# A change to a kernel

A Trainium2 kernel in raw Bass. Each change is traced through the code before it is run; then its result is given, and at the end why.

## The inputs

From the reference program:

~~~python
D_MODEL = 1024
BATCH = 1
SEQ = 512
DEPTH = 1
HEAD_DIM = 64
GRID_W = 64
NA_HEADS = 8
NA_KH = 8
NA_KW = 16
DIL_CONFIGS = ((128, 1), (512, 4), (2048, 16))
DIL_HEADS_PER_GROUP = 4
DIL_HEADS = DIL_HEADS_PER_GROUP * len(DIL_CONFIGS)
DIL_QBLOCK = 64
ROT_DIM = HEAD_DIM // 4
ROPE_THETA = 500000.0
D_FF = -(-8 * D_MODEL // (3 * 256)) * 256
EPS = 1e-6
NEG_INF = -1e30
WA = NA_HEADS * HEAD_DIM
WB = DIL_HEADS * HEAD_DIM
WB_OUT = DIL_HEADS_PER_GROUP * HEAD_DIM
W_IN = 3 * WA + 3 * WB + 2 * D_MODEL
f32 = jnp.float32
DEPTH_2 = 2
CTX_LEN = 256
N_MIXERS = 2
NORM_EPS = 1e-6
ATTN_HEADS = 16
ATTN_KV_HEADS = 4
HEAD_DIM_2 = D_MODEL // ATTN_HEADS
ATTN_GROUP = ATTN_HEADS // ATTN_KV_HEADS
Q_WIDTH = ATTN_HEADS * HEAD_DIM_2
KV_WIDTH = ATTN_KV_HEADS * HEAD_DIM_2
QKV_WIDTH = Q_WIDTH + 2 * KV_WIDTH
AXIS_DIM = HEAD_DIM_2 // 2
ROPE_THETA_2 = 10000.0
Q_BLOCK = 128
HGRN_WIDTH = D_MODEL
HGRN_EXPAND = 128
HGRN_HEADS = HGRN_WIDTH // HGRN_EXPAND
HGRN_DK = HGRN_EXPAND
def setup_inputs(seed=0):
    out = dict(first_inputs(seed))
    for name, value in second_inputs(seed + 1).items():
        if name != "x":
            out[name + "_2"] = value
    return out
def setup_inputs(seed=0):
    import zlib
    import numpy as np
    out = dict(_drawn_inputs(seed))
    spreads = {}
    factors = {'b_ada': 3.108,
     'g_norm1': 8.0,
     'g_norm2': 3.509,
     'b_gate': 8.0,
     'g_qa': 8.0,
     'g_ka': 8.0,
     'g_qb': 8.0,
     'g_kb': 8.0,
     'rpb': 8.0,
     'ctx_2': 4.189,
     'norm_mix_w_2': 3.746,
     'norm_ffn_w_2': 2.685,
     'attn_q_norm_2': 8.0,
     'attn_k_norm_2': 8.0,
     'hgrn_out_norm_2': 24.217}
    for name, (base, spread) in spreads.items():
        noise = np.random.default_rng([zlib.crc32(name.encode()), seed]).standard_normal(out[name].shape)
        drawn = base * np.exp(spread * noise) if base else spread * noise
        out[name] = __import__('jax').numpy.asarray(drawn.astype(out[name].dtype))
    for name, factor in factors.items():
        out[name] = (out[name] * factor).astype(out[name].dtype)
    return out
~~~

## The kernel

This version passes the check below. Parts that the changes do not touch are left out, as marked.

~~~python
from collections import namedtuple
from contextlib import ExitStack
import numpy as np
import concourse.bass as bass
from concourse import mybir
F32 = mybir.dt.float32
F32R = mybir.dt.float32r
BF16 = mybir.dt.bfloat16
U8 = mybir.dt.uint8
ALU = mybir.AluOpType
ACT = mybir.ActivationFunctionType
AX = mybir.AxisListType
NT = 512
NC = 256
TT = NT + NC
# ... lines 16 to 20 left out
USZ = 1024
# ... lines 22 to 25 left out
    ident = np.eye(128, dtype=np.float32)
# ... lines 27 to 59 left out
    mdl = np.zeros((128, 4, 768), np.float32)
# ... lines 61 to 67 left out
    masks = (mdl.reshape(128, 3072).view(np.uint32) >> 16).astype(np.uint16)
    masks = np.ascontiguousarray(masks).view(np.float32)
# ... lines 70 to 73 left out
        lo = (i // b) % 2 == 0
# ... lines 75 to 101 left out
    def __init__(self, ap, free=()):
        self.ap, self.rdy, self.free, self.busy = ap, [], list(free), False
class Ring:
    def __init__(self, aps, free=()):
        self.cells = [Cell(a, free) for a in aps]
        self.n = 0
    def peek(self):
        return self.cells[self.n % len(self.cells)]
    def next(self):
        c = self.cells[self.n % len(self.cells)]
        self.n += 1
        return c
# ... lines 114 to 117 left out
        self.T, self.cell, self.f, self.tok, self.late, self.apart = T, W["r"].next(), W["f"], [], [], []
        self.split, self.bank = 6, None
class Part:
    def __init__(self, c0, T, x, x_rdy, h):
        self.c0, self.T, self.x, self.x_rdy, self.h = c0, T, x, [list(t) for t in x_rdy], h
# ... lines 123 to 125 left out
        self.hi, self.lo, self.rdy, self.free = hi, lo, [], list(free)
Dma = namedtuple("Dma", "queue dst src waits name")
# ... lines 128 to 137 left out
Coef = namedtuple("Coef", "out scale gain t_mod")
Chunk = namedtuple("Chunk", "out terms first last waits t_done")
VCopy = namedtuple("VCopy", "on dst src t_mm t_free t_done")
# ... lines 141 to 151 stand in the diff
GSum = namedtuple("GSum", "s1 s2 hi lo t_in t_add t_free t_hi t_lo")
Resid = namedtuple("Resid", "x src gate n t_mm t_gate t_x t_done")
SiluF = namedtuple("SiluF", "src out t_mm t_free t_done")
# ... lines 155 to 181 left out
        self.eng, self.sems, self.seen = eng, sems, {}
    def wait_ge(self, *toks):
        most = {}
        for name, v in flat(toks):
            most[name] = max(most.get(name, 0), v)
        for name, v in most.items():
            if v > self.seen.get(name, 0):
                self.seen[name] = v
                self.eng.wait_ge(self.sems[name], v)
def build_program(nc, t_in, out):
    plan = []
    count, last = {}, {}
    def put(step):
        plan.append(type(step)(*map(frozen, step)))
    def tick(name, n=1):
        count[name] = count.get(name, 0) + n
        last[name[0]] = (name, count[name])
        return (name, count[name])
# ... lines 200 to 202 left out
    def dma(queue, dst, src, *waits, name=None):
        if name is None:
            name = f"d{len(dma_names)}"
        if name not in dma_names:
# ... lines 207 to 213 stand in the diff
        at = base[0]
        base[0] += (n * size + 31) // 32 * 32
        return place(name, [128, n], dt, at), at
    XL, _ = fixed("XL", 8 * NT)
    XC, XC_at = fixed("XC", 8 * NC)
    HLh, _ = fixed("HLh", 8 * NT, F32R)
    HLl, _ = fixed("HLl", 8 * NT, F32R)
# ... lines 221 to 226 left out
    CONST, _ = fixed("CONST", 640)
    COL, _ = fixed("COL", NCOLS)
    MOD1, _ = fixed("MOD1", 48)
    MOD2, _ = fixed("MOD2", 96)
    MOD3, _ = fixed("MOD3", 96)
    COEF, _ = fixed("COEF", 48)
    SMALL, _ = fixed("SMALL", 16)
    ROPE, _ = fixed("ROPE", 1024)
    LBS, _ = fixed("LBS", 40)
    AR = base[0]
    END = 229344
    ident, ones, bones, perm1, perm2 = (CONST[:, 128 * k:128 * k + 128] for k in range(5))
# ... lines 239 to 245 stand in the diff
    def give(b, *tok):
        b.free = list(flat(tok))
# ... lines 248 to 263 left out
    def getunit(src, rows, cols):
        u = Unit()
        u.key = (src, rows, cols)
        u.nk, u.n = len(rows), sum(n for _, n in cols)
        u.k, u.first_at, u.rel, u.rel_at = len(units), len(plan), None, None
        locate(u)
        shape = lambda t: t[:, 0:u.sz].rearrange("p (k n) -> p k n", k=u.nk)
        u.buf = RAW[u.k % NRAW][:, 0:u.sz]
        u.w, u.hi, u.lo = shape(RAW[u.k % NRAW]), shape(SHI[u.k % NSPL]), shape(SLO[u.k % NSPL])
        u.raw, u.on = f"d_raw{u.k % NRAW}", low_on[0]
        low_n[u.on] += 1
        u.tok = (u.on + "_lo", low_n[u.on])
# ... lines 276 to 284 left out
        u.key, u.nk, u.n = (src, m), 1, USZ
        locate(u)
        u.buf, u.raw = cell.ap, cell.raw
        u.t_free, u.at = list(cell.free), cell.at
# ... lines 289 to 293 left out
    def with_splits(steps):
        at, p = [], 0
# ... lines 296 to 307 left out
        at.sort(key=lambda q: q[0])
        done, n = [], 0
        for i, st in enumerate(steps):
# ... lines 311 to 321 left out
    work = [0.0]
    def arena(specs, free, end=END):
        at, rings = AR, {}
        for name, (n, cols, dt, size) in specs.items():
# ... lines 326 to 361 left out
        for _ in gen:
            pass
    def main_with(bg, main, every):
        for i, _ in enumerate(main, 1):
# ... lines 366 to 378 left out
        for _ in range(n):
# ... lines 380 to 407 left out
        cell.free, cell.at = [t], len(plan)
# ... lines 409 to 414 left out
    def mod(layer, part, k, ctxv=0):
# ... lines 416 to 424 left out
    def coef(layer, part, g, ctxv=0):
        c0 = 8 * (coef_n[0] % 6)
# ... lines 427 to 434 left out
        toks = []
# ... lines 436 to 456 left out
        s.free = [t_add]
        sq.tok = [t_add]
# ... lines 459 to 462 left out
        t_mm, t_ln, t_rs = tick("p_stat"), tick("a_ln"), tick("a_rs")
        out = a if sq.bank is None else b.ap
        put(Rstd(out, [(a, sq.tok)] + [(s.ap[:, 0:sq.T], t) for s, t in sq.apart], b.ap[:, 0:sq.T], b.free, t_mm, t_ln, t_rs))
        for s, _ in sq.apart:
# ... lines 467 to 475 left out
        r.free = [t1]
# ... lines 477 to 480 left out
        s.free = [t2, t3]
        h_rdy[k] = [t2, t3]
    def proj(u, c0, parts):
        toks = []
        for o, h, rdy, t_free in parts:
# ... lines 486 to 496 left out
    def accum(us_of, hid, parts, stats=()):
# ... lines 498 to 552 left out
    def headnorm(sq, bank, src, t_mm, T, gain, W, dst, t_dfree, views=None):
# ... lines 554 to 561 left out
        s.free = [t2]
        give(b2, t3)
        r.free = [t5]
        give(bank, t5)
        return t5
    def roped(n, t_n, T, perm, W, dst, t_dfree, t_rope, dview=None, xview=None):
# ... lines 568 to 574 left out
        n.free = [t9]
        r2.free = [t9]
        return t9
    flipv = [0]
    def vproj(src, c0, ntok, lhs, dst, dtok, dfree):
        ua = [getunit(src, ktiles(4 * a, 4), seg(c0, 256)) for a in range(2)]
        for i in range(ntok):
# ... lines 582 to 597 left out
            on = "a" if flipv[0] else "v"
# ... lines 599 to 602 left out
            yield
    flip = [0]
# ... lines 605 to 651 stand in the diff
                    toks[h].append(t2)
# ... lines 653 to 686 stand in the diff
        n = len(pairs)
        for i in range(n + 4):
            turn, read = 0 <= i - 2 < n, 0 <= i - 3 < n
            if turn:
                shares(pairs[i - 2])
            turns = s2(pairs[i - 2]) if turn else iter(())
            for _ in turns:
# ... lines 694 to 700 stand in the diff
                finish(pairs[i - 3][0], *done)
                if "done" in pairs[i - 3][1]:
                    emitted.add(pairs[i - 3][1]["done"])
# ... lines 704 to 710 left out
    def out_split(o, t_o, src, hi, lo, t_free):
        t1, t2 = tick("a_ohi"), tick("g_olo")
        put(OutSplit(src, hi, lo, t_o, t_free, t1, t2))
        o.free = [t1, t2]
        return [t1, t2]
    def gates(layer, part, ctxv=0):
# ... lines 717 to 725 left out
    def projected(src, cols, srcs):
        if (src, cols) in ready:
# ... lines 728 to 732 left out
        toks = yield from proj(u, 0, [(b.ap[:, 0:T], hh, rdy, b.free) for b, (c0, T, hh, rdy) in zip(bs, srcs)])
# ... lines 734 to 756 left out
    def normed_part(part, st, cf, t_cf, shift, W, hfree, scaled=None):
        W = {"f": scaled or W["f"]}
        rs = rstd(st)
        yield
        late = None
# ... lines 762 to 768 left out
    def turnover(us, wide, hid, accs, others, norm_of, keys, wait):
        side, starts, now = [], [], 0
        st = accs[-1][2]
        st.late, st.split = [st.f.cells.pop() for _ in range(3)], 5
# ... lines 773 to 789 left out
        for n, (part, gate, st) in enumerate(accs):
# ... lines 791 to 796 left out
        parts = others + [p for p, _, _ in accs]
        tiles = []
        for src, cols, ctx in keys:
            u = getunit(src, ktiles(0, 8), cols)
            tiles.append((u, take(), take() if ctx else None))
        done = {}
        for part in parts:
# ... lines 804 to 825 left out
        for (src, cols, ctx), (u, bl, bc) in zip(keys, tiles):
# ... lines 827 to 830 left out
    def joined(lats, ctx=None):
# ... lines 832 to 844 left out
    c_at = END - 3 * 4 * USZ
# ... lines 846 to 863 left out
    t_eps, t_g8 = tick("v_eps", 2), tick("v_g8", 3)
    put(Setup(d_col))
# ... lines 866 to 874 stand in the diff
    obs = [[place(f"ob{n}{j}", [128, NT], F32R, XC_at + (4096, 0)[j] + 2048 * i)[:, :] for i, n in enumerate("hl")]
           for j in range(2)]
    oa = [(oah[:, NT * k:NT * k + NT], oal[:, NT * k:NT * k + NT]) for k in range(4)]
    ob = [tuple(o) for o in obs]
    oa_rdy, ob_rdy = [[] for _ in range(4)], [[] for _ in range(2)]
    MK = W["mk"].cells[0].ap
# ... lines 881 to 883 left out
    for i, c in enumerate(ada_cells + early):
        c.at = 6.5 + 0.01 * i
# ... lines 886 to 892 stand in the diff
    put(Table("natural_log_exp_and_others"))
    first_splits.append(len(plan))
# ... lines 895 to 898 left out
    def v_tiles(k):
        if k % 2 == 0:
            v_tiles.unit = getunit("w_in", ktiles(k, 2), seg(1024, 512))
        u, toks = v_tiles.unit, []
# ... lines 903 to 911 left out
    def started():
        o = COEF[:, 0:8]
        late = None
        def pair(k):
# ... lines 916 to 919 left out
        for k in range(8):
# ... lines 921 to 934 left out
            toks = v_tiles(k)
# ... lines 936 to 938 left out
    toks = started()
    t_first = mod_tok[(0, 15)]
    scores.cells[1].free = st.bank.free
    for c in (W["va"].cells + W["qa"].cells + W["vb"].cells + W["qb"].cells + W["e"].cells):
        c.free = [t_first]
    MK = W["mk"].cells[0].ap.bitcast(BF16)
    d_mask, d_rope = [], []
    for i, (b, t) in enumerate(zip(v_banks, toks)):
        on = "av"[i % 2]
# ... lines 948 to 954 left out
    scores.cells[0].free = [t_first, t_c1]
# ... lines 956 to 958 left out
    va = W["va"].cells[0].ap.rearrange("p (t n) -> p t n", t=4)
    va_tok = []
# ... lines 961 to 995 left out
    mdl = MK.rearrange("p (r n) -> p r n", r=4)
    windows = ((128, 256, 0), (0, 384, 256), (0, 256, 640))
    biases = {}
    def bias_load(n, t_free):
        if n < 24:
            c = W["bi"].next()
            k, h, wide = n % 6 // 2, 2 * (n // 6) + n % 2, windows[n % 6 // 2]
# ... lines 1003 to 1005 left out
    def bias_done(n, tok):
        W["bi"].cells[n % 5].free = [tok]
        bias_load(n + 5, tok)
    for n in range(5):
# ... lines 1010 to 1040 stand in the diff
    vb_tok = []
    v4 = [nc.dram_tensor(f"v4_{g}", [NT, 256], F32, kind="Internal").ap() for g in range(3)]
    v4_tok = {}
    def dl_values(g):
        toks = []
# ... lines 1046 to 1077 left out
                c.free = [c2.free for c2 in W["e"].cells]
        return e2.next()
    def dl_items(j):
# ... lines 1081 to 1087 stand in the diff
                    for g in range(3):
                        q, k = qb_cells[("q", g, j)], qb_cells[("k", g, j)]
                        o = (slice(0, 512), slice(512, 640), slice(640, 768))[g]
# ... lines 1091 to 1109 stand in the diff
            qb_cells[(w_, g, 0)] = W["qb"].cells[2 * g + (w_ == "k")]
    gated = {}
    def gate_proj(m, off, W):
# ... lines 1113 to 1144 left out
    dense += [dl_qk(0, g, w) for g in range(2) for w in "qk"]
    dense += [dl_values(2), dl_qk(0, 2, "q"), dl_turned(2), dl_qk(0, 2, "k")]
    dense += [after("na 3 done"), qb2_cells()]
# ... lines 1148 to 1154 stand in the diff
    def ctx_part(gate):
        return (NT, NC, gate, xc, xc_rdy)
    def merge(W, hid):
        for p in range(4):
            hs = [hid[(2 * p + q) % len(hid)] for q in range(2)]
# ... lines 1160 to 1202 left out
    def ffn(W, hid, li, srcs, accs):
        done = 0
        groups = [list(range(4 * g, min(4 * g + 4, FT))) for g in range(6)]
        pend = []
        def out_of(g):
            tiles = groups[g]
            def us(c0):
                wide = USZ // len(tiles)
# ... lines 1211 to 1244 left out
    blk = all_now()
    W = arena({"hh": (6, 512, F32R, 4), "hl": (6, 512, F32R, 4), "f": (4, 512, F32, 4), "r": (2, 512, F32, 4)}, blk, c_at)
# ... lines 1247 to 1249 left out
    cdump.free = blk
# ... lines 1251 to 1266 left out
        c.free = all_now()
    ctx = Part(NT, NC, xc, xc_rdy, hc)
    def ctx_norm(free):
        one, two = (c.ap for c in W["r"].cells)
        own = {"r": Ring([one[:, 0:256]], free), "f": Ring([two[:, 0:256], two[:, 256:512]], free)}
        st = Stats(NC, own)
# ... lines 1273 to 1279 left out
        for i, _ in enumerate(main):
# ... lines 1281 to 1286 left out
        c.free = all_now()
# ... lines 1288 to 1294 left out
             lambda p, st, f: normed_part(p, st, cf, t_cf, lambda k: (mod(1, 0, k, 0), mtok(1, k)), H2, hfree, f),
             [("qkv", c, True) for c in (*kcols, qcols(0))], 5)
# ... lines 1297 to 1304 stand in the diff
        if ("qkv", cols) in ready:
            (b1, b2), (t1, t2) = ready.pop(("qkv", cols))
# ... lines 1307 to 1338 left out
    v2 = W["v"].cells[0].ap.rearrange("p (t n) -> p t n", t=6)
    v2_tok = []
    kcells = W["k"].cells
    qcell = {}
    def qtile(i):
        qcell[i] = W["q"].next()
# ... lines 1345 to 1374 stand in the diff
    vals = vproj("qkv", 1280, 6, lhs_cat, lambda i: v2[:, i, :], v2_tok, blk)
    def some_of(gen, n):
        for _ in range(n):
# ... lines 1378 to 1400 left out
    def with_ctx(us, layer, part, norm_part, gain, at, keys, wait):
        H2, lats = halves(W), lat_halves()
        ctx = Part(NT, NC, xc, xc_rdy, hc)
# ... lines 1404 to 1411 left out
    W = arena({"hh": (6, TT, F32R, 4), "hl": (6, TT, F32R, 4), "f": (4, TT, F32, 4), "r": (2, 512, F32, 4)}, all_now(), c_at)
    hid = hids(W)
    def with_mask(main):
        for i, _ in enumerate(main):
# ... lines 1416 to 1424 left out
    blk = all_now()
    W = arena({"v": (1, 6 * 256, F32, 4), "xy": (4, 2 * TT, F32, 4), "kk": (2, TT, F32, 4), "q": (2, NT, F32, 4),
               "sg": (2, NT, F32, 4), "t": (2, TT + 1, F32, 4), "ek": (1, TT + 1, F32, 4), "eq": (1, NT, F32, 4),
               "R": (1, 2 * NT, F32, 4), "A": (1, NT, F32, 4), "kt": (1, TT + 1, F32, 4), "S": (4, 128, F32, 4),
               "f": (1, NT, F32, 4), "r": (1, NT, F32, 4), "hh": (2, NT, F32R, 4), "hl": (2, NT, F32R, 4),
               "pe": (4, 8, F32, 4), "de": (4, 8, F32, 4)}, blk)
# ... lines 1431 to 1434 left out
    HM = HMASK.rearrange("p (l n) -> p l n", l=7)
    t_zero = tick("v_zero")
    put(Zero(W["kt"].cells[0].ap[:, 0:1], blk, t_zero))
    H = {}
# ... lines 1439 to 1443 left out
        bs, toks = yield from projected("hin", seg(2048 + 1024 * d + 128 * h, 128), cat)
# ... lines 1445 to 1449 left out
        for b, t, (c0, T, _, _) in zip(bs, toks, cat):
# ... lines 1451 to 1479 left out
        bs, toks = yield from projected("hin", seg(128 * h, 128), cat[:1])
# ... lines 1481 to 1484 left out
        q.rdy = [t]
# ... lines 1486 to 1491 left out
        bs, toks = yield from projected("hin", seg(1024 + 128 * h, 128), cat[:1])
# ... lines 1493 to 1498 left out
        s.rdy = [t_s]
# ... lines 1500 to 1577 left out
    def hlevels(h, At, a_tok):
        q = H[("q", h)]
        cells = [H[(h, d)][0] for d in range(2)]
        done = {}
        def left(lv):
            b = 1 << lv
            n = NT // (2 * b)
            R = W["R"].next()
# ... lines 1586 to 1624 left out
    def hhead(h):
# ... lines 1626 to 1634 left out
        R = W["R"].next()
        t = tick("g_diag")
        put(DiagK(R.ap[:, 0:NT], kf.ap[:, 0:NT], kb.ap[:, 0:NT], [kf.rdy, kb.rdy], R.free, t))
        kf.free = [kf.rdy, t]
        kb.free = [kb.rdy, t]
# ... lines 1640 to 1649 left out
        R.free = [t1]
# ... lines 1651 to 1711 left out
    def hwo(h0, stats=()):
# ... lines 1713 to 1724 left out
        c.rdy = []
# ... lines 1726 to 1748 left out
    W = arena({"hh": (6, NT, F32R, 4), "hl": (6, NT, F32R, 4), "f": (4, NT, F32, 4), "r": (2, 512, F32, 4)}, all_now())
# ... lines 1750 to 1764 left out
    with ExitStack() as ctx:
        S = {}
        for n in [*count, "a_hi", "g_lo", "v_lo", *(f"d_raw{i}" for i in range(NRAW))]:
            S[n] = ctx.enter_context(nc.semaphore("s_" + n))
        block = ctx.enter_context(nc.Block())
# ... lines 1770 to 1784 left out
        def _(eng):
# ... lines 1786 to 1795 left out
            def split(st):
# ... lines 1797 to 1802 left out
            def rstd_(st):
# ... lines 1804 to 1806 left out
                eng.activation(st.acc, st.acc, ACT.Exp, scale=-0.5).then_inc(S["a_rs"], 1)
            def norm_a(st):
                a.wait_ge(st.t_done, st.t_bias, st.t_hfree)
                eng.activation(st.hi, st.out, ACT.Identity, bias=st.bias).then_inc(S["a_nhi"], 1)
            def vcopy(st):
                if st.on == "a":
                    a.wait_ge(st.t_mm, st.t_free)
                    eng.activation(st.dst, st.src, ACT.Copy).then_inc(S["a_vcopy"], 1)
# ... lines 1815 to 1817 left out
            def hnorm(st):
                a.wait_ge(st.t_mm, st.t_rfree, t_eps)
                eng.activation(st.r, st.bank, ACT.Ln, scale=1.0 / 64, bias=eps).then_inc(S["a_hln"], 1)
# ... lines 1821 to 1831 stand in the diff
                    eng.activation(st.p, st.bank[:, 0:128 * len(st.blocks)], ACT.Copy).then_inc(S["a_flip"], 1)
            def share(st):
                a.wait_ge(st.t_rec, st.t_dfree, d_const)
# ... lines 1835 to 1841 stand in the diff
            def gate(st):
                a.wait_ge(st.t_mm, st.t_free)
                eng.activation(st.out, st.src, ACT.Sigmoid, bias=st.bias).then_inc(S["a_gate"], 1)
            def gsum(st):
                a.wait_ge(st.t_add, st.t_free)
                eng.activation(st.hi, st.s1, ACT.Copy).then_inc(S["a_ghi"], 1)
# ... lines 1848 to 1850 left out
            def up(st):
                a.wait_ge(st.t_mul, st.t_free)
                eng.activation(st.hi, st.f, ACT.Copy).then_inc(S["a_uhi"], 1)
            def lowerb(st):
                a.wait_ge(("v_lb", 3))
                eng.activation(LB[:, 1:3, :], LB[:, 1:3, :], ACT.Exp).then_inc(S["a_lb"], 1)
# ... lines 1857 to 1877 left out
            def scan_k(st):
                a.wait_ge(st.t_in, st.t_free)
                if st.back == 0:
                    for i in st.tiles:
                        at = slice(128 * i, 128 * i + 128)
                        eng.activation(st.ek[:, at], st.y[:, at], ACT.Exp, scale=-1.0,
                                       bias=st.pend[:, i:i + 1]).then_inc(S["a_eke"], 1)
                else:
                    eng.activation(st.ek[:, 128:TT], st.y[:, 128:TT], ACT.Exp).then_inc(S["a_eke"], 1)
            def scan_q(st):
# ... lines 1888 to 1890 left out
                else:
                    for i in range(4):
                        at = slice(128 * i, 128 * i + 128)
                        eng.activation(st.eq[:, at], st.x[:, at], ACT.Exp, scale=-1.0,
                                       bias=st.pend[:, i:i + 1]).then_inc(S["a_eqe"], 1)
# ... lines 1896 to 1974 left out
        def _(eng):
# ... lines 1976 to 2003 left out
            def coef_(st):
                v.wait_ge(st.t_mod)
                eng.scalar_tensor_tensor(out=st.out, in0=st.scale, scalar=1.0, in1=st.gain, op0=ALU.add,
                                         op1=ALU.mult).then_inc(S["v_coef"], 1)
            def vcopy(st):
                if st.on == "v":
                    v.wait_ge(st.t_mm, st.t_free)
                    eng.tensor_copy(st.dst, st.src).then_inc(S["v_vcopy"], 1)
            def hnorm(st):
# ... lines 2013 to 2017 left out
                eng.scalar_tensor_tensor(out=d, in0=s, scalar=st.gain, in1=r, op0=ALU.mult,
                                         op1=ALU.mult).then_inc(S["v_head"], 1)
            def hrope(st):
# ... lines 2021 to 2035 stand in the diff
                    eng.tensor_copy(st.p, st.bank[:, 0:128 * len(st.blocks)]).then_inc(S["v_flip"], 1)
            def share(st):
                v.wait_ge(st.t_exp)
# ... lines 2039 to 2045 stand in the diff
            def gsum(st):
                v.wait_ge(st.t_in)
                eng.tensor_tensor(st.s1, st.s1, st.s2, ALU.add).then_inc(S["v_gsum"], 1)
                v.wait_ge(st.t_hi, st.t_add, st.t_free)
                eng.tensor_tensor(st.lo, st.s1, st.hi.bitcast(F32), ALU.subtract).then_inc(S["v_glo"], 1)
            def resid(st):
                v.wait_ge(st.t_mm, st.t_gate, st.t_x)
                eng.scalar_tensor_tensor(out=st.x, in0=st.src, scalar=st.gate, in1=st.x, op0=ALU.mult,
                                         op1=ALU.add).then_inc(S["v_res"], 1)
            def up(st):
                v.wait_ge(st.t_mm, st.t_silu)
                eng.tensor_tensor(st.f, st.f, st.src, ALU.mult).then_inc(S["v_up"], 1)
                v.wait_ge(st.t_hi, st.t_mul, st.t_free)
                eng.tensor_tensor(st.lo, st.f, st.hi.bitcast(F32), ALU.subtract).then_inc(S["v_ulo"], 1)
# ... lines 2060 to 2143 left out
        def _(eng):
# ... lines 2145 to 2161 left out
            def hnorm(st):
                p.wait_ge(st.t_sq, st.t_bank, d_const)
                eng.matmul(st.bank, bones, st.sq, start=True, stop=True).then_inc(S["p_head"], 1)
            def hrope(st):
                p.wait_ge(st.t_x, st.t_bank)
# ... lines 2167 to 2179 stand in the diff
                    i = eng.transpose(st.bank[:, 128 * j:128 * j + 128], e, ident)
# ... lines 2181 to 2192 stand in the diff
                for i in range(4):
                    s = slice(128 * i, 128 * i + 128)
                    x = eng.matmul(st.bank[:, s], st.r[:, s], st.q[:, s], start=True, stop=True)
                x.then_inc(S["p_diag"], 1)
            def scan_t(st):
                p.wait_ge(st.t_in, st.t_bank)
# ... lines 2199 to 2204 left out
            def scan_s(st):
                p.wait_ge(st.t_in, st.t_bank)
# ... lines 2207 to 2230 left out
def small_columns(x):
# ... lines 2232 to 2234 left out
    parts = {
# ... lines 2236 to 2244 left out
def bias_windows(rpb):
# ... lines 2246 to 2250 left out
    parts = []
# ... lines 2252 to 2272 left out
        _, rows, cols = u.key
# ... lines 2274 to 2288 left out
def arrays_of(inputs, units):
# ... lines 2290 to 2298 left out
    arrays["k_w"][:w.size] = w
    return {"in_" + k: np.ascontiguousarray(v) for k, v in arrays.items()}
# ... lines 2301 to 2307 stand in the diff
    return np.ascontiguousarray(y.T).reshape(1, 512, 1024)
~~~

## The check

Each version is built for the chip and then run in the instruction-level simulator with its race detector on. The run must end, and the outputs must be finite and agree with the reference within bounds. A version can fail by a data race, a semaphore race, a deadlock, NaN or inf, wrong values, a read of memory that it has not written, or a refusal by the build. The simulator fills memory that was never written with NaN and refuses most reads of bytes that still belong to an earlier tile.

## Change 1, to the kernel above

~~~diff
--- before.py
+++ after.py
@@ -141,11 +141,12 @@
 HSq = namedtuple("HSq", "src out t_mm t_free t_done")
 HNorm = namedtuple("HNorm", "sq bank n r src dst dview rview gain t_sq t_bank t_mm t_rfree t_ln t_rs t_dfree t_done")
 HRope = namedtuple("HRope", "perm x bank r2 sin cos dst dview xview t_x t_bank t_mm t_r2free t_rope t_sin t_cos t_dfree t_done")
-Score = namedtuple("Score", "mms ps e m mask t_q t_ps t_mm t_efree t_mfree t_mask t_max t_exp")
+Score = namedtuple("Score", "tiles t_q t_ps t_mm t_efree t_max t_exp")
+ScoreTile = namedtuple("ScoreTile", "mms ps e m mask t_mask t_mfree")
 Flip = namedtuple("Flip", "blocks bank p on t_exp t_bank t_mm t_pfree t_done")
 Share = namedtuple("Share", "m dg t_exp t_rec t_dfree t_done")
-Pv = namedtuple("Pv", "p nk bank values dg t_p t_v t_dg t_bank t_mm")
-OutNorm = namedtuple("OutNorm", "bank o t_mm t_free t_rb t_done")
+Pv = namedtuple("Pv", "tiles p bank values dg t_p t_v t_dg t_bank t_mm")
+OutNorm = namedtuple("OutNorm", "bank o n t_mm t_free t_rb t_done")
 OutSplit = namedtuple("OutSplit", "src hi lo t_in t_free t_hi t_lo")
 Gate = namedtuple("Gate", "src out bias t_mm t_free t_done")
 GMul = namedtuple("GMul", "sg src t_mm t_sg t_done")
@@ -207,7 +208,7 @@
             dma_names.append(name)
         put(Dma(queue, dst, src, list(waits), name))
         return tick(name, 16)
-    base = [16512]
+    base = [4224]
     def place(name, shape, dt, at):
         return nc.alloc_sbuf_tensor_at(name, shape, dt, offset=at)
     def fixed(name, n, dt=F32, size=4):
@@ -239,7 +240,7 @@
     MODS = (MOD1, MOD2, MOD3)
     PS = nc.alloc_psum_tensor("PS", [128, 8 * 512], F32)
     banks = [Cell(PS[:, 512 * i:512 * i + 512]) for i in range(8)]
-    scores = Ring([PS[:, 0:768], PS[:, 1024:1792]])
+    scores = Ring([PS[:, 0:1024], PS[:, 1024:2048]])
     free_banks = [4, 5, 6, 7]
     def take():
         return banks[free_banks.pop(0)]
@@ -605,47 +606,51 @@
     def attention(items, W, finish):
         st, exps, dgs = {}, {}, {}
         def s1(pair):
-            mms, t_q, used = [], [], []
+            sizes, t_q, used, tiles = pair[0]["sizes"], [], [], []
+            n = len(sizes)
             for it in pair:
-                mm, t = it["scores"]()
-                work[0] += 2 * sum(at.stop - at.start for at, _, _ in mm)
-                mms.append(mm)
+                mms, t = it["scores"]()
+                work[0] += 2 * sum(sizes)
                 t_q += t
-                used.append((it["e"](), W["m"].next(), scores.next()))
-            n = pair[0]["n"]
-            masks, t_mask = zip(*(it.get("mask", (None, None)) for it in pair))
-            t_mm, t_max, t_exp = tick("p_score", 2), tick("v_max", 2), tick("a_exp", 2)
-            put(Score(mms, [ps.ap[:, 0:n] for _, _, ps in used], [e.ap[:, 0:n] for e, _, _ in used],
-                      [m.ap for _, m, _ in used], masks, t_q, [ps.free for _, _, ps in used], t_mm,
-                      [e.free for e, _, _ in used], [m.free for _, m, _ in used], t_mask, t_max, t_exp))
-            for h, (it, (e, m, ps)) in enumerate(zip(pair, used)):
-                one = lambda t: (t[0], t[1] - 1 + h)
-                ps.free = [one(t_max) if masks[h] else one(t_exp)]
-                if "masked" in it:
-                    it["masked"](one(t_max))
-                st[id(it)] = (e, one(t_exp))
-                exps[id(it)] = (m, one(t_exp))
+                used.append((mms, it["e"](), scores.next()))
+            t_mm, t_max, t_exp = tick("p_score", 2), tick("v_max", 2 * n), tick("a_exp", 2 * n)
+            one = lambda t, i, h: (t[0], t[1] - 2 * n + 1 + n * h + i)
+            t_efree = [e.free for _, e, _ in used]
+            t_ps = [ps.free for _, _, ps in used]
+            for it, (_, e, ps) in zip(pair, used):
+                st[id(it)], exps[id(it)] = (e, []), []
+            for h, (it, (mms, e, ps)) in enumerate(zip(pair, used)):
+                for i, size in enumerate(sizes):
+                    m, (mask, t_mask) = W["m"].next(), it["mask"](i)
+                    c0, at = it["at"][i], sum(sizes[0:i])
+                    tiles.append(ScoreTile(mms[i], ps.ap[:, c0:c0 + size], e.ap[:, at:at + size], m.ap, mask, t_mask, m.free))
+                    ps.free = [one(t_exp if mask is None else t_max, i, h)]
+                    st[id(it)][1].append(one(t_exp, i, h))
+                    exps[id(it)].append((m, one(t_exp, i, h)))
+            put(Score(tiles, t_q, t_ps, t_mm, t_efree, t_max, t_exp))
+            for i in range(n):
+                for h, it in enumerate(pair):
+                    it["masked"](i, one(t_max, i, h))
+            for it in pair:
                 it["scored_by"](t_mm)
         def s2(pair):
             es, t_es = zip(*(st[id(it)] for it in pair))
-            nk = pair[0]["n"] // 128
-            wide = W["pt"].peek().ap.shape[1] >= 2 * pair[0]["n"]
-            cells = [W["pt"].next()] * 2 if wide else [W["pt"].next(), W["pt"].next()]
-            at = (0, nk) if wide else (0, 0)
+            sizes = pair[0]["sizes"]
+            nk = sum(sizes) // 128
+            tile_of = [i for i, size in enumerate(sizes) for _ in range(size // 128)]
+            p = W["pt"].next()
             blocks = [(h, j) for h in range(2) for j in range(nk)]
-            step = 4 if wide else 3
             toks = [[], []]
-            for n0 in range(0, 2 * nk, step):
-                part = blocks[n0:n0 + step]
+            for n0 in range(0, 2 * nk, 4):
+                part = blocks[n0:n0 + 4]
                 hs = sorted({h for h, _ in part})
                 b = take()
                 flip[0] ^= 1
                 on = "a" if flip[0] else "v"
                 work[0] += 256 * len(part)
                 t_mm, t2 = tick("p_flip"), tick(on + "_flip")
-                p, (h0, j0) = cells[hs[0]], part[0]
-                dst = p.ap[:, 128 * (at[h0] + j0):128 * (at[h0] + j0 + len(part))]
-                put(Flip([es[h].ap[:, 128 * j:128 * j + 128] for h, j in part], b.ap, dst, on, [t_es[h] for h in hs],
+                dst = p.ap[:, 128 * n0:128 * (n0 + len(part))]
+                put(Flip([es[h].ap[:, 128 * j:128 * j + 128] for h, j in part], b.ap, dst, on, [t_es[h][tile_of[j]] for h, j in part],
                          b.free, t_mm, p.free, t2))
                 give(b, t2)
                 for h in hs:
@@ -653,34 +658,34 @@
                     es[h].free = [t_mm]
                 yield
             for h, it in enumerate(pair):
-                st[id(it)] = (cells[h], at[h], toks[h])
+                st[id(it)] = (p, h * nk, toks[h])
         def shares(pair):
             d, toks = W["dg"].next(), []
             for h, it in enumerate(pair):
-                m, t_exp = exps.pop(id(it))
-                t_rec, t = tick("v_rec"), tick("a_share")
-                put(Share(m.ap, d.ap[:, 64 * h:64 * h + 64], t_exp, t_rec, d.free, t))
-                m.free = [t]
-                toks.append(t)
+                for i, (m, t_exp) in enumerate(exps.pop(id(it))):
+                    t_rec, t = tick("v_rec"), tick("a_share")
+                    put(Share(m.ap, d.ap[:, 128 * i + 64 * h:128 * i + 64 * h + 64], t_exp, t_rec, d.free, t))
+                    m.free = [t]
+                    toks.append(t)
             d.rdy = toks
             dgs[id(pair[0])] = d
         def s3(pair):
             ps, at, toks = zip(*(st.pop(id(it)) for it in pair))
             d = dgs.pop(id(pair[0]))
-            nk = pair[0]["n"] // 128
-            b = take()
-            vals = [[it["values"](j) for j in range(nk)] for it in pair]
-            work[0] += 512 * nk + 256
+            counts = [size // 128 for size in pair[0]["sizes"]]
+            nk, b = sum(counts), take()
+            vals = [[it["values"](i, j) for i, c in enumerate(counts) for j in range(c)] for it in pair]
+            work[0] += 512 * nk + 256 * len(counts)
             t_mm = tick("p_pv")
-            put(Pv([p.ap[:, 128 * a:128 * (a + nk)] for p, a in zip(ps, at)], nk, b.ap, [[v for v, _ in vs] for vs in vals], d.ap, list(toks),
+            put(Pv(counts, [p.ap[:, 128 * a:128 * (a + nk)] for p, a in zip(ps, at)], b.ap, [[v for v, _ in vs] for vs in vals], d.ap, list(toks),
                    vals[0][0][1], d.rdy, b.free, t_mm))
             for c in (*ps, d):
                 c.free = [t_mm]
             return b, t_mm
-        def normed(b, t_mm):
+        def normed(n, b, t_mm):
             o = W["o"].next()
             t_rb, t = tick("a_rb"), tick("v_onorm")
-            put(OutNorm(b.ap, o.ap, t_mm, o.free, t_rb, t))
+            put(OutNorm(b.ap, o.ap[:, 0:n], n, t_mm, o.free, t_rb, t))
             give(b, t)
             return o, t
         pairs = [items[i:i + 2] for i in range(0, len(items), 2)]
@@ -694,7 +699,7 @@
                 yield
                 break
             if read:
-                done = normed(*s3(pairs[i - 3]))
+                done = normed(128 * len(pairs[i - 3][0]["sizes"]), *s3(pairs[i - 3]))
                 yield
             yield from turns
             if read:
@@ -866,9 +871,9 @@
     LB = LBS[:, :].rearrange("p (a k) -> p a k", a=5)
     l0, l1 = (COL[:, COLS[n][0]:COLS[n][0] + 8] for n in ("lb0", "lb1"))
     W = arena({"va": (1, 4 * 512, F32, 4), "qa": (4, 512, F32, 4), "vb": (1, 3 * 4 * 256, F32, 4),
-               "qb": (6, 512, F32, 4), "mk": (1, 1536, F32, 4), "bi": (5, 384, F32, 4), "e": (4, 384, F32, 4),
-               "f": (4, 512, F32, 4), "pt": (3, 768, F32, 4), "r": (2, 512, F32, 4), "o": (2, 128, F32, 4), "dg": (2, 128, F32, 4),
-               "m": (8, 8, F32, 4)}, [])
+               "qb": (6, 512, F32, 4), "mk": (1, 1536, F32, 4), "bi": (5, 384, F32, 4), "e": (4, 640, F32, 4),
+               "f": (4, 512, F32, 4), "pt": (2, 1536, F32, 4), "r": (2, 512, F32, 4), "o": (2, 256, F32, 4), "dg": (2, 256, F32, 4),
+               "m": (16, 8, F32, 4)}, [])
     qb2 = [place(f"qb2_{i}", [128, 512], F32, AR + 2048 * i)[:, :] for i in range(6)]
     oah = place("oah", [128, 4 * NT], F32R, HCh_at)
     oal = place("oal", [128, 4 * NT], F32R, HCl_at)
@@ -886,7 +891,7 @@
     loads = {m: ada_load(0, m, c) for m, c in zip(first, [None] * 2 + early)}
     st = Stats(NT, W)
     st.bank = Cell(PS[:, 1024:1536])
-    st.late, st.split = [*W["pt"].cells, *W["f"].cells], 1
+    st.late, st.split = [W["e"].cells[0], *W["pt"].cells, *W["f"].cells], 1
     first_splits = []
     for k in range(8):
         square(st, k, xl[k], xl_rdy[k])
@@ -1010,31 +1015,34 @@
         bias_load(n, t_first)
     def na_items(j):
         res = []
-        for t in range(4):
+        for two in range(2):
+            keys = ((0, 256), (0, 384)) if two == 0 else ((128, 384), (256, 256))
             for h in range(2):
-                k0, k1 = max(0, t - 1), min(3, t + 1)
-                n = 128 * (k1 - k0 + 1)
-                it = {"n": n, "t": t, "j": j, "h": h}
-                block = 6 * j + 2 * (0, 1, 1, 2)[t] + h
-                def scores(t=t, h=h, k0=k0, n=n, it=it, block=block):
+                it = {"sizes": [n for _, n in keys], "at": (0, 512), "two": two, "j": j}
+                block = lambda i, two=two, h=h: 6 * j + 2 * ((0, 1), (1, 2))[two][i] + h
+                def scores(two=two, h=h, keys=keys):
                     q, k = qa_cells[("q", j)], qa_cells[("k", j)]
-                    it["mask"] = biases[block]
                     p0 = 64 * h
-                    return [(slice(0, n), q.ap[p0:p0 + 64, 128 * t:128 * t + 128],
-                             k.ap[p0:p0 + 64, 128 * k0:128 * k0 + n])], [q.rdy, k.rdy]
-                def scored_by(tok, t=t, h=h):
-                    if t == 3 and h == 1:
+                    mms = []
+                    for i, (k0, n) in enumerate(keys):
+                        q0 = 128 * (2 * two + i)
+                        mms.append([(slice(0, n), q.ap[p0:p0 + 64, q0:q0 + 128], k.ap[p0:p0 + 64, k0:k0 + n])])
+                    return mms, [q.rdy, k.rdy]
+                def scored_by(tok, last=two == 1 and h == 1):
+                    if last:
                         qa_cells[("q", j)].free = [tok]
                         qa_cells[("k", j)].free = [tok]
+                def masked(i, tok, two=two, block=block):
+                    if (two, i) != (0, 1):
+                        bias_done(block(i), tok)
                 it["scores"], it["scored_by"], it["e"] = scores, scored_by, W["e"].next
-                if t != 1:
-                    it["masked"] = lambda tok, block=block: bias_done(block, tok)
-                it["values"] = lambda jj, k0=k0, h=h: (va[:, k0 + jj, 128 * j + 64 * h:128 * j + 64 * h + 64], va_tok)
+                it["mask"], it["masked"] = lambda i, block=block: biases[block(i)], masked
+                it["values"] = lambda i, jj, keys=keys, h=h: (va[:, keys[i][0] // 128 + jj, 128 * j + 64 * h:128 * j + 64 * h + 64], va_tok)
                 res.append(it)
         return res
     def na_make(it, o, t_o):
-        j, t = it["j"], it["t"]
-        v = lambda a: a.rearrange("p (r c) -> p c r", r=8)[:, 16 * t:16 * t + 16, :]
+        j, two = it["j"], it["two"]
+        v = lambda a: a.rearrange("p (r c) -> p c r", r=8)[:, 32 * two:32 * two + 32, :]
         src = o.ap.rearrange("p (c r) -> p c r", r=8)
         oa_rdy[j] += out_split(o, t_o, src, v(oa[j][0]), v(oa[j][1]), [])
     vb = W["vb"].cells[0].ap.rearrange("p (g t n) -> p g t n", g=3, t=4)
@@ -1081,7 +1089,7 @@
         res = []
         for r in range(4):
             for h in range(2):
-                it = {"n": 768, "r": r, "j": j, "h": h}
+                it = {"sizes": [768], "at": (0,), "r": r, "j": j}
                 def scores(r=r, h=h):
                     p0 = 64 * h
                     mms, toks = [], []
@@ -1091,19 +1099,19 @@
                         kk = k.ap[p0:p0 + 64, 0:512] if g == 0 else k.ap[p0:p0 + 64, 128 * r:128 * r + 128]
                         mms.append((o, q.ap[p0:p0 + 64, 128 * r:128 * r + 128], kk))
                         toks += [q.rdy, k.rdy]
-                    return mms, toks
-                def values(jj, r=r, h=h):
+                    return [mms], toks
+                def values(i, jj, r=r, h=h):
                     c = 128 * j + 64 * h
                     g, t = (0, jj) if jj < 4 else (jj - 3, r)
                     return vb[:, g, t, c:c + 64], vb_tok
                 it["scores"], it["values"], it["e"] = scores, values, dl_e
-                it["scored_by"] = lambda tok: None
-                it["mask"] = (mdl[:, r, :], d_mask)
+                it["scored_by"], it["masked"] = lambda tok: None, lambda i, tok: None
+                it["mask"] = lambda i, r=r: (mdl[:, r, :], d_mask)
                 res.append(it)
         return res
     def dl_make(it, o, t_o):
         j, r = it["j"], it["r"]
-        ob_rdy[j] += out_split(o, t_o, o.ap, ob[j][0][:, r:NT:4], ob[j][1][:, r:NT:4],
+        ob_rdy[j] += out_split(o, t_o, o.ap[:, 0:128], ob[j][0][:, r:NT:4], ob[j][1][:, r:NT:4],
                                [mtok(0, 47)] if j else [])
     for g in range(3):
         for w_ in ("q", "k"):
@@ -1148,7 +1156,7 @@
     dense += [dl_qk(1, g, w) for g in range(3) for w in "qk"]
     dense += [early_gate(0, 0), early_gate(0, 8), note("turned"), early_gate(1, 0), early_gate(1, 8)]
     dense += [some(bg, 32)]
-    first_out = lambda it, o, t: (na_make if "t" in it else dl_make)(it, o, t)
+    first_out = lambda it, o, t: (na_make if "two" in it else dl_make)(it, o, t)
     weave((attention(heads, W, first_out), 0.6), (bgz(pipelined(dense)), 1.0))
     def lat_part(gate):
         return (0, NT, gate, xl, xl_rdy)
@@ -1297,8 +1305,8 @@
     joined(lats, ctx)
     blk = all_now()
     W = arena({"f": (4, 512, F32, 4), "r": (2, 512, F32, 4), "hh": (2, TT, F32R, 4), "hl": (2, TT, F32R, 4),
-               "q": (2, TT, F32, 4), "k": (2, TT, F32, 4), "v": (1, 6 * 256, F32, 4), "e": (4, TT, F32, 4),
-               "pt": (2, 2 * TT, F32, 4), "o": (2, 128, F32, 4), "dg": (2, 128, F32, 4), "m": (8, 8, F32, 4)}, blk, c_at)
+               "q": (2, TT, F32, 4), "k": (2, TT, F32, 4), "v": (1, 6 * 256, F32, 4), "e": (4, 1024, F32, 4),
+               "pt": (2, 2048, F32, 4), "o": (2, 256, F32, 4), "dg": (2, 256, F32, 4), "m": (16, 8, F32, 4)}, blk, c_at)
     hid = hids(W)
     cat = [(0, NT, hl, hl_rdy), (NT, NC, hc, hc_rdy)]
     def qk2(cell, cols, g, name):
@@ -1345,30 +1353,35 @@
         return (yield from qk2(qcell[i], qcols(i), gaq8, f"q2 {i}"))
     def att_items(i, hslot):
         res = []
-        todo = [(*tile, h) for tile in (("l", 0), ("c", 0), ("l", 1), ("l", 2), ("c", 1), ("l", 3)) for h in range(2)]
-        for kind, t, h in todo:
-            c0 = 128 * t + (0 if kind == "l" else NT)
-            k0, n = (0, TT) if kind == "l" else (NT, NC)
-            it = {"n": n, "c0": c0, "h": h, "hs": hslot}
-            def scores(c0=c0, k0=k0, n=n, h=h):
-                q, k = qcell[i], kcells[i // 4]
-                p0 = 64 * h
-                mms = [(slice(a, min(a + 512, n)), q.ap[p0:p0 + 64, c0:c0 + 128],
-                        k.ap[p0:p0 + 64, k0 + a:k0 + min(a + 512, n)]) for a in range(0, n, 512)]
-                return mms, [q.rdy, k.rdy]
-            def scored_by(tok, last=(kind == "l" and t == 3 and h == 1)):
-                if last:
-                    qcell[i].free = [tok]
-            kv = 2 * (i // 4) + h
-            it["scores"], it["scored_by"], it["e"] = scores, scored_by, W["e"].next
-            it["values"] = lambda jj, kv=kv, t0=(0 if kind == "l" else 4): (v2[:, t0 + jj, 64 * kv:64 * kv + 64], v2_tok)
-            res.append(it)
+        for tiles in ((2, 4), (0,), (3, 5), (1,)):
+            for h in range(2):
+                it = {"sizes": [TT if t < 4 else NC for t in tiles], "at": (0, TT), "tiles": tiles, "hs": hslot}
+                def scores(tiles=tiles, h=h):
+                    q, k = qcell[i], kcells[i // 4]
+                    p0, mms = 64 * h, []
+                    for t in tiles:
+                        k0 = 0 if t < 4 else NT
+                        mms.append([(slice(a - k0, min(a + 512, TT) - k0), q.ap[p0:p0 + 64, 128 * t:128 * t + 128],
+                                     k.ap[p0:p0 + 64, a:min(a + 512, TT)]) for a in range(k0, TT, 512)])
+                    return mms, [q.rdy, k.rdy]
+                def scored_by(tok, last=tiles == (1,) and h == 1):
+                    if last:
+                        qcell[i].free = [tok]
+                kv = 2 * (i // 4) + h
+                it["scores"], it["scored_by"], it["e"] = scores, scored_by, W["e"].next
+                it["mask"], it["masked"] = lambda i: (None, None), lambda i, tok: None
+                it["values"] = lambda i, jj, kv=kv, tiles=tiles: (v2[:, jj + (0 if tiles[i] < 4 else 4), 64 * kv:64 * kv + 64], v2_tok)
+                res.append(it)
         return res
     def make2(it, o, t_o):
-        h, c0 = it["hs"], it["c0"]
-        if c0 == 0:
+        h, (t, *ctx) = it["hs"], it["tiles"]
+        if t == 2:
             h.rdy = []
-        h.rdy += out_split(o, t_o, o.ap, h.hi[:, c0:c0 + 128], h.lo[:, c0:c0 + 128], h.free)
+        if ctx:
+            v = lambda a: a.rearrange("p (a n) -> p a n", n=256)[:, 1:3, 128 * (t - 2):128 * (t - 1)]
+            h.rdy += out_split(o, t_o, o.ap.rearrange("p (a n) -> p a n", a=2), v(h.hi), v(h.lo), h.free)
+        else:
+            h.rdy += out_split(o, t_o, o.ap[:, 0:128], h.hi[:, 128 * t:128 * t + 128], h.lo[:, 128 * t:128 * t + 128], h.free)
     def out2(i, hs):
         return accum(lambda c0: ([getunit("awo", (qcols(i),), seg(c0, 512))], 512),
                      [hs], [lat_part(gates(1, 2, 0)), ctx_part(gates(1, 2, 1))])
@@ -1821,11 +1834,12 @@
                 a.wait_ge(st.t_ln)
                 eng.activation(st.r, st.r, ACT.Exp, scale=-0.5).then_inc(S["a_hrs"], 1)
             def score(st):
-                for h in range(2):
-                    a.wait_ge((st.t_max[0], st.t_max[1] - 1 + h), st.t_efree[h])
-                    src, sign = (st.e[h], -1.0) if st.mask[h] is not None else (st.ps[h], 1.0)
-                    eng.activation(st.e[h], src, ACT.Exp, scale=sign, bias=st.m[h][:, 1:2],
-                                   accum_out=st.m[h][:, 2:3]).then_inc(S["a_exp"], 1)
+                n = len(st.tiles) // 2
+                for i, x in enumerate(st.tiles):
+                    a.wait_ge((st.t_max[0], st.t_max[1] - n * (1 - i // n)), st.t_efree[i // n])
+                    src, sign = (x.e, -1.0) if x.mask is not None else (x.ps, 1.0)
+                    eng.activation(x.e, src, ACT.Exp, scale=sign, bias=x.m[:, 1:2],
+                                   accum_out=x.m[:, 2:3]).then_inc(S["a_exp"], 1)
             def flip_(st):
                 if st.on == "a":
                     a.wait_ge(st.t_mm, st.t_pfree)
@@ -1835,7 +1849,7 @@
                 eng.activation(st.dg, ones[:, 0:64], ACT.Copy, scale=st.m[:, 3:4]).then_inc(S["a_share"], 1)
             def onorm(st):
                 a.wait_ge(st.t_mm, st.t_free)
-                eng.activation(st.o, st.bank[:, 128:256], ACT.Copy).then_inc(S["a_rb"], 1)
+                eng.activation(st.o, st.bank[:, st.n:2 * st.n], ACT.Copy).then_inc(S["a_rb"], 1)
             def osplit(st):
                 a.wait_ge(st.t_in, st.t_free)
                 eng.activation(st.hi, st.src, ACT.Copy).then_inc(S["a_ohi"], 1)
@@ -2021,15 +2035,16 @@
                 v.wait_ge(st.t_mm, st.t_r2free, st.t_rope)
                 eng.tensor_tensor(st.r2, st.bank, st.sin, ALU.mult).then_inc(S["v_sin"], 1)
             def score(st):
-                for h in range(2):
-                    v.wait_ge((st.t_mm[0], st.t_mm[1] - 1 + h), st.t_mfree[h])
-                    low = st.m[h][:, 1:2]
-                    if st.mask[h] is not None:
-                        v.wait_ge(st.t_mask[h], st.t_efree[h])
-                        eng.tensor_tensor_reduce(st.e[h], st.ps[h], st.mask[h], -1.0, 3e38, ALU.add, ALU.min,
+                n = len(st.tiles) // 2
+                for i, x in enumerate(st.tiles):
+                    v.wait_ge((st.t_mm[0], st.t_mm[1] - 1 + i // n), x.t_mfree)
+                    low = x.m[:, 1:2]
+                    if x.mask is not None:
+                        v.wait_ge(x.t_mask, st.t_efree[i // n])
+                        eng.tensor_tensor_reduce(x.e, x.ps, x.mask, -1.0, 3e38, ALU.add, ALU.min,
                                                  low).then_inc(S["v_max"], 1)
                     else:
-                        eng.tensor_reduce(low, st.ps[h], AX.X, ALU.max, negate=True).then_inc(S["v_max"], 1)
+                        eng.tensor_reduce(low, x.ps, AX.X, ALU.max, negate=True).then_inc(S["v_max"], 1)
             def flip_(st):
                 if st.on == "v":
                     v.wait_ge(st.t_mm, st.t_pfree)
@@ -2039,7 +2054,7 @@
                 eng.reciprocal(st.m[:, 3:4], st.m[:, 2:3]).then_inc(S["v_rec"], 1)
             def onorm(st):
                 v.wait_ge(st.t_mm, st.t_rb)
-                eng.tensor_tensor(st.o, st.bank[:, 0:128], st.o, ALU.mult).then_inc(S["v_onorm"], 1)
+                eng.tensor_tensor(st.o, st.bank[:, 0:st.n], st.o, ALU.mult).then_inc(S["v_onorm"], 1)
             def gmul(st):
                 v.wait_ge(st.t_mm, st.t_sg)
                 eng.tensor_tensor(st.sg, st.sg, st.src, ALU.mult).then_inc(S["v_gmul"], 1)
@@ -2167,13 +2182,15 @@
                 eng.matmul(st.bank, st.perm, st.x, start=True, stop=True).then_inc(S["p_perm"], 1)
             def score(st):
                 p.wait_ge(st.t_q, st.t_ps)
-                parts = len(st.mms[0])
-                for j in range(parts):
-                    for h in range(2):
-                        at, q, k = st.mms[h][j]
-                        i = eng.matmul(st.ps[h][:, at], q, k, start=True, stop=True)
-                        if j == parts - 1:
-                            i.then_inc(S["p_score"], 1)
+                n = len(st.tiles) // 2
+                for t in range(n):
+                    parts = len(st.tiles[t].mms)
+                    for j in range(parts):
+                        for x in (st.tiles[t], st.tiles[n + t]):
+                            at, q, k = x.mms[j]
+                            i = eng.matmul(x.ps[:, at], q, k, start=True, stop=True)
+                            if t == n - 1 and j == parts - 1:
+                                i.then_inc(S["p_score"], 1)
             def flip_(st):
                 p.wait_ge(st.t_exp, st.t_bank)
                 for j, e in enumerate(st.blocks):
@@ -2181,12 +2198,18 @@
                 i.then_inc(S["p_flip"], 1)
             def pv(st):
                 p.wait_ge(st.t_dg, st.t_bank)
-                eng.transpose(st.bank[:, 128:256], st.dg, ident)
+                n = 128 * len(st.tiles)
+                for c in range(0, n, 128):
+                    eng.transpose(st.bank[:, n + c:n + c + 128], st.dg[:, c:c + 128], ident)
                 p.wait_ge(st.t_p, st.t_v)
-                for j in range(st.nk):
-                    for h in range(2):
-                        i = eng.matmul(st.bank[64 * h:64 * h + 64, 0:128], st.values[h][j], st.p[h][:, 128 * j:128 * j + 128],
-                                       start=j == 0, stop=j == st.nk - 1)
+                j = 0
+                for t, nk in enumerate(st.tiles):
+                    at = slice(128 * t, 128 * t + 128)
+                    for k in range(nk):
+                        for h in range(2):
+                            i = eng.matmul(st.bank[64 * h:64 * h + 64, at], st.values[h][j], st.p[h][:, 128 * j:128 * j + 128],
+                                           start=k == 0, stop=k == nk - 1)
+                        j += 1
                 i.then_inc(S["p_pv"], 1)
             def diag_q(st):
                 p.wait_ge(st.t_in, st.t_bank)
@@ -2301,7 +2324,7 @@
 def kernel(**inputs):
     import concourse.bacc as bacc
     from concourse.bass_utils import run_bass_kernel_spmd
-    nc = bacc.Bacc("TRN2", target_bir_lowering=False, num_devices=1)
+    nc = bacc.Bacc("TRN2", target_bir_lowering=False, num_devices=1, dynamic_dma_scratch_size=4096)
     units = build(nc)
     r = run_bass_kernel_spmd(nc, [arrays_of(inputs, units)], core_ids=[0])
     y = r.results[0]["out_0"]
~~~

### Trace

1. Hunks in order.
- Tuples: `Score` holds `ScoreTile`s, `Pv` gains `tiles`, `OutNorm` gains `n`.
- `base` moves from 16512 to 4224, with `dynamic_dma_scratch_size=4096` in the last hunk.
- The `scores` cells become PS[0:1024] (banks 0-1) and PS[1024:2048] (banks 2-3).
- `s1`: several query tiles per item; `v_max` and `a_exp` tick 2n; `ps.free` is set per tile.
- `s2`, `shares`, `s3`, `normed`: one `pt` cell per pair, one share per tile, width n.
- First arena: e 4×640, pt 2×1536, o and dg 256 wide, m 16 cells. `st.late` is refilled.
- `na_items` has two tiles at columns (0, 512). `dl_items` has one tile. The second arena has e 1024 and pt 2048.
- `att_items` takes tiles (2,4), (0,), (3,5), (1,) with `"at": (0, TT)`.
- Engine bodies: `score` on ACT, DVE and PE, `onorm`, `pv`.

2. Token arithmetic for n=2, counts from 0. `t_max` = 4 and `one(t,i,h)` = 4−4+1+2h+i: h0 gets 1, 2 and h1 gets 3, 4. This matches the order of `tiles` (h outer). ACT waits on `t_max − n*(1 − i//n)`: 2 for head 0, 4 for head 1, so each exp follows both reductions of its head. PE increments `p_score` on the last part of the last tile, head 0 then head 1; DVE waits on `t_mm−1+i//n`. The Trainium skill (TensorE: Matmul & The Clock Gate) states that matmuls complete in program order, so the earlier parts are covered. For n=1 the waits reduce to the old values.

3. Do ACT and DVE meet in one PSUM bank in `att_items`? Tile 2 covers columns 0:768 and tile 4 covers 768:1024, so both lie in bank 1. DVE reduces both before ACT starts that head (step 2), and head 1 lies in banks 2-3. The ACT wait closes this. The matmul slices are (0,512) and (512,768) for tile 2. For tile 4, a=512 gives slice(0,256), which is PSUM 768:1024. Each stays within one bank, and each is `start=True, stop=True`, so cleared bits do no harm. `ps.free` ends at the last tile's exp. The Trainium skill (PSUM — Partial Sum Buffer) gives the ScalarE and VectorE queues as strict FIFO, and the earlier exp of that head precedes it on the same engine.

4. `na_items` shapes. For two=0 the sizes are 256 and 384; for two=1, 384 and 256. The sum 640 equals the e cell. PSUM holds 0:384 and 512:896, one bank each. nk=5 gives 10 blocks, flips of 4, 4 and 2, and 1280 columns of 1536. Keys equal the old windows: t=0 (0,256), t=1 (0,384), t=2 (128,384), t=3 (256,256). Blocks are 2·(0,1,1,2)+h as before. For dl, 768 exceeds 640, but `dl_e` draws from `e2`, whose cells are left out; their width is not printed. The dl pt need is 2·768 = 1536, which fits exactly. For att the need is 2·1024 = 2048, which also fits.

5. Bias ring, five cells, with block n in cell n%5. Blocks 0-4 are preloaded. Pair two=0, j=0 reads 0 and 2 (h0), 1 and 3 (h1). `masked` runs i outer: done(0) loads 5, done(1) loads 6, and (0,1) is skipped. Pair two=1 reads 2, 4, 3, 5, all loaded. Then done(2), done(3), done(4), done(5) load 7, 8, 9, 10 in rising order, so `W["bi"].next()` gives cell n%5 each time. Pair j=1, two=0 reads 6, 8, 7, 9, all present. Each load waits on the `v_max` token of that block's last reader, and `biases[block(i)]` is looked up before the new loads. The ring order holds through block 23.

6. m ring. s1(i) takes 4 cells. `shares` runs for pair i−2, so three pairs hold at most 12 of 16 cells. A reused cell carries the `a_share` token through `x.t_mfree`, which is read after its share was emitted.

7. pt ring of two. s2(i−2) takes a cell while s3(i−3) still holds the other. The cell taken was last read by s3(i−4), whose `c.free = [t_mm]` was set one trip earlier. `p.free` therefore guards all flips of the pair.

8. e release. `es[h].free = [t_mm]` is overwritten per flip and ends at the last flip that touches h. A flip waits on the exp of each of its blocks through `tile_of[j]`. The DVE write of `x.e` waits on `t_efree`, captured before the put. The two tiles write disjoint columns, so no overlap arises.

9. `pv`, n=256. The transposes of dg columns 0:128 and 128:256 go to bank columns 256:384 and 384:512, and the outputs go to 0:128 and 128:256. Does a `start` break an open group? Head 0 writes quadrants 0-1 and head 1 quadrants 2-3. Tile 0's group ends before tile 1 starts, and a start clears bits, not data. `shares` writes dg at 128i+64h, so all 256 columns are written before `d.rdy`; for n=128 only 0:128 is read. `onorm` has ACT read n:2n, then DVE read 0:n after `t_rb`, so the two engines are serialised.

10. Output views. `na_make`: o (256) as (c r) with r=8 gives [32, 8], against columns 32·two:32·two+32; old tile t covered 16t, which agrees. `make2`: `hh` is 768 wide, so n=256 gives three rows, and rows 1:3 start at 256 and 512. For t=2 the slice 0:128 gives 256:384 (tile 2) and 512:640 (tile 4). For t=3 it gives 384:512 and 640:768. `h.rdy` is reset at t == 2, the first pair. `qcell[i].free` is set at tiles (1,), the last pair. Values for ctx tiles start at v2 row 4.

11. Space. The first arena grows by e 4096, pt 3072, o 1024, dg 1024 and m 256: 9472 bytes. The second grows by e 4096, pt 4096, o 1024, dg 1024 and m 256: 10496 bytes. AR drops by 12288, so both end lower than before. The base 4224 is 4096+128, as 16512 was 16384+128. Whether any DMA runs on the GpSimd queue and fills the smaller scratch is in lines left out.

12. Bank 3 and bank 1's upper half are now used by scores. `free_banks` is 4-7, and `st.bank` at 1024:1536 passes its release to `scores.cells[1].free`. The banks behind `v_banks` are not printed. `scores.cells[0].free = [t_first, t_c1]` guards banks 0-1, and the old cells already covered banks 1 and 3 in part.

13. `st.late` keeps seven cells: one e cell (640 wide, at least 512), two pt, four f. The loop `c.free = [t_first]` overwrites the release of `W["e"].cells[0]`, while pt cells keep theirs. Does the first score write race with the statistics matmul reading e0? The DVE write waits on `p_score`, whose PE step waits on `t_ps`, which includes `scores.cells[1].free = st.bank.free` for head 1. The scores also depend on q and k, which derive from the normalised input, so the write follows those reads through the chain.

14. No traced step reaches a fault. The riskiest new access is the shared bank 1 in `att_items`, closed by `a.wait_ge((st.t_max[0], st.t_max[1] - n * (1 - i // n)), ...)`. Remaining risks are the dropped release of e0, the unprinted `e2` placement, and the smaller scratch. The forecast is a pass.

Verdict before the run: it passes the check (chance of passing: 70 in 100).

### Result

The version passed the check. It also gave the right result on a Trainium2 chip.

## Why change 1 passed

A near version failed with a data race:

~~~text
PsumBankConflict: PSUM bank conflict (core 0): DVE READ(PS) and the earlier PE WRITE(PS) both use PSUM bank 1, partitions 0-31, and nothing orders them: the earlier instruction is PE instruction #4265 and engine DVE is only synchronized with PE instructions through #4263.
Prior Instruction I-17539 :  PE Matmult out=[dt.float32@PS_set+768:[[4096, 128], [1, 256]]] in=[dt.float32@k_94_188_set+512:[[768, 64], [1, 256]], dt.float32@q_92_186_set+512:[[768, 64], [1, 128]]] start_tensor_calc=True stop_tensor_calc=True tile_size=(64, 128) tile_position=(0, 0)  update:S[s_p_score]++1
[cut]
~~~

From that version to this one:

~~~diff
--- before.py
+++ after.py
@@ -614,21 +614,22 @@
                 t_q += t
                 used.append((mms, it["e"](), scores.next()))
-            t_mm, t_max, t_exp = tick("p_score", 2 * n), tick("v_max", 2 * n), tick("a_exp", 2 * n)
-            one = lambda t, i, h: (t[0], t[1] - 2 * n + 1 + 2 * i + h)
+            t_mm, t_max, t_exp = tick("p_score", 2), tick("v_max", 2 * n), tick("a_exp", 2 * n)
+            one = lambda t, i, h: (t[0], t[1] - 2 * n + 1 + n * h + i)
             t_efree = [e.free for _, e, _ in used]
             t_ps = [ps.free for _, _, ps in used]
             for it, (_, e, ps) in zip(pair, used):
                 st[id(it)], exps[id(it)] = (e, []), []
-            for i, size in enumerate(sizes):
-                at = sum(sizes[0:i])
-                for h, (it, (mms, e, ps)) in enumerate(zip(pair, used)):
+            for h, (it, (mms, e, ps)) in enumerate(zip(pair, used)):
+                for i, size in enumerate(sizes):
                     m, (mask, t_mask) = W["m"].next(), it["mask"](i)
-                    c0 = it["at"][i]
+                    c0, at = it["at"][i], sum(sizes[0:i])
                     tiles.append(ScoreTile(mms[i], ps.ap[:, c0:c0 + size], e.ap[:, at:at + size], m.ap, mask, t_mask, m.free))
                     ps.free = [one(t_exp if mask is None else t_max, i, h)]
                     st[id(it)][1].append(one(t_exp, i, h))
                     exps[id(it)].append((m, one(t_exp, i, h)))
+            put(Score(tiles, t_q, t_ps, t_mm, t_efree, t_max, t_exp))
+            for i in range(n):
+                for h, it in enumerate(pair):
                     it["masked"](i, one(t_max, i, h))
-            put(Score(tiles, t_q, t_ps, t_mm, t_efree, t_max, t_exp))
             for it in pair:
                 it["scored_by"](t_mm)
@@ -1834,6 +1835,7 @@
                 eng.activation(st.r, st.r, ACT.Exp, scale=-0.5).then_inc(S["a_hrs"], 1)
             def score(st):
+                n = len(st.tiles) // 2
                 for i, x in enumerate(st.tiles):
-                    a.wait_ge((st.t_max[0], st.t_max[1] - len(st.tiles) + 1 + i), st.t_efree[i % 2])
+                    a.wait_ge((st.t_max[0], st.t_max[1] - n * (1 - i // n)), st.t_efree[i // n])
                     src, sign = (x.e, -1.0) if x.mask is not None else (x.ps, 1.0)
                     eng.activation(x.e, src, ACT.Exp, scale=sign, bias=x.m[:, 1:2],
@@ -2034,9 +2036,10 @@
                 eng.tensor_tensor(st.r2, st.bank, st.sin, ALU.mult).then_inc(S["v_sin"], 1)
             def score(st):
+                n = len(st.tiles) // 2
                 for i, x in enumerate(st.tiles):
-                    v.wait_ge((st.t_mm[0], st.t_mm[1] - len(st.tiles) + 1 + i), x.t_mfree)
+                    v.wait_ge((st.t_mm[0], st.t_mm[1] - 1 + i // n), x.t_mfree)
                     low = x.m[:, 1:2]
                     if x.mask is not None:
-                        v.wait_ge(x.t_mask, st.t_efree[i % 2])
+                        v.wait_ge(x.t_mask, st.t_efree[i // n])
                         eng.tensor_tensor_reduce(x.e, x.ps, x.mask, -1.0, 3e38, ALU.add, ALU.min,
                                                  low).then_inc(S["v_max"], 1)
@@ -2180,11 +2183,12 @@
             def score(st):
                 p.wait_ge(st.t_q, st.t_ps)
-                for n in range(0, len(st.tiles), 2):
-                    parts = len(st.tiles[n].mms)
+                n = len(st.tiles) // 2
+                for t in range(n):
+                    parts = len(st.tiles[t].mms)
                     for j in range(parts):
-                        for x in st.tiles[n:n + 2]:
+                        for x in (st.tiles[t], st.tiles[n + t]):
                             at, q, k = x.mms[j]
                             i = eng.matmul(x.ps[:, at], q, k, start=True, stop=True)
-                            if j == parts - 1:
+                            if t == n - 1 and j == parts - 1:
                                 i.then_inc(S["p_score"], 1)
             def flip_(st):
~~~

The weak place is PSUM bank 1 (bank 3 for head 1). In `att_items`, `"at": (0, TT)` puts tile 2 at columns 0:768 and tile 4 at 768:1024, so the two share a bank. The rule comes from the Trainium skill (PSUM — Partial Sum Buffer): two engines on one bank and quadrant collide even at different addresses.

The near version incremented `p_score` per tile (`if j == parts - 1`), so DVE could reduce the latent tile as soon as its own matmuls ended. The message names the unordered write: I-17539, `PS_set+768`, 256 columns, with q and k at +512. That is the head 0 context tile with query columns from 512, tile 4. DVE is synchronised through #4263 and the write is #4265. This fits head 0's last latent part, then head 1's, then this matmul. The DVE instruction is cut from the message; it is likely the `tensor_reduce` of tile 2.

This version increments only `if t == n - 1 and j == parts - 1`, and DVE waits on `st.t_mm[1] - 1 + i // n`. A head's banks are therefore fully written before any read. ACT's wait on `st.t_max[1] - n * (1 - i // n)` keeps each exp behind both reductions of its head; no run shown here drops that wait alone.

The trace in hindsight. Step 2 decided the case: it traced `p_score` to the last part of the last tile and the DVE wait to `t_mm−1+i//n`. Steps 3 and 14 found the shared bank 1 and tested ACT against DVE on it. The PE write against the DVE read, which the near version hit, was never posed as a question, and step 14 credits only the ACT wait. Steps 4 (`e2` width), 11 (GpSimd DMAs and the smaller scratch), 12 (`v_banks`) and 13 (the release of e0 through `st.bank.free`) rested on left-out lines. The pass and the correct chip result settle them for this run, not by proof.

To carry over. When a change packs two matmul outputs into one PSUM bank, check every engine pair on that bank. Here the reader's semaphore must come from the last matmul into the bank or a later one, and ACT and DVE must be ordered on it; this version has ACT wait for all DVE reads of it, not only those of its own columns.
